# A change to a kernel

A Trainium2 kernel in raw Bass. Each change is traced through the code before it is run; then its result is given, and at the end why.

## The inputs

From the reference program:

~~~python
D_MODEL = 1024
BATCH = 1
SEQ = 256
DEPTH = 2
CHUNK = 64
GDN_HEADS = 8
GDN_DK = 128
GDN_DV = 128
GDN_CONV = 4
GDN_QK = GDN_HEADS * GDN_DK
GDN_V = GDN_HEADS * GDN_DV
GDN_IN = 2 * GDN_QK + 2 * GDN_V + 2 * GDN_HEADS
GDN_DT_MIN = 1e-3
GDN_DT_MAX = 1e-1
S5_GROUP = 16
S5_GROUPS = D_MODEL // S5_GROUP
S5_STATE = 64
S5_DT_MIN = 1e-3
S5_DT_MAX = 1e-1
D_FF = 11 * D_MODEL // 4
N_EXPERTS = 8
TOP_K = 2
D_FF_EXPERT = D_FF // 2
N_EVEN = (DEPTH + 1) // 2
N_ODD = DEPTH // 2
ALPHA = (2 * DEPTH) ** 0.25
BETA_INIT = (8 * DEPTH) ** -0.25
LN_EPS = 1e-5
NORM_EPS = 1e-6
DEPTH_2 = 1
MIX_WIDTH = D_MODEL
POOL_WIDTH = MIX_WIDTH // 2
POOL_WINDOWS = (2, 4, 8, 16)
N_POOL_GROUPS = len(POOL_WINDOWS)
POOL_GROUP = POOL_WIDTH // N_POOL_GROUPS
NA_WIDTH = MIX_WIDTH - POOL_WIDTH
NA_HEAD_DIM = 64
NA_HEADS = NA_WIDTH // NA_HEAD_DIM
GRID_W = 64
WIN_ROWS = 8
WIN_COLS = 16
COL_BLOCK = 16
COL_BAND = 2 * WIN_COLS
N_COL_BLOCKS = GRID_W // COL_BLOCK
D_FF_2 = 4 * D_MODEL
EPS = 1e-6
def setup_inputs(seed=0):
    out = dict(first_inputs(seed))
    for name, value in second_inputs(seed + 1).items():
        if name != "x":
            out[name + "_2"] = value
    return out
def setup_inputs(seed=0):
    import zlib
    import numpy as np
    out = dict(_drawn_inputs(seed))
    spreads = {}
    factors = {'gdn_norm_g': 8.0,
     's5_lam_re': 64.0,
     's5_lam_im': 21.404,
     's5_log_dt': 23.218,
     's5_b_re': 34.46,
     's5_b_im': 4.076,
     's5_c_re': 46.272,
     's5_c_im': 38.592,
     'moe_b_router': 8.0,
     'norm_mix_g_2': 4.599,
     'norm_mlp_g_2': 3.384,
     'final_g_2': 8.265}
    for name, (base, spread) in spreads.items():
        noise = np.random.default_rng([zlib.crc32(name.encode()), seed]).standard_normal(out[name].shape)
        drawn = base * np.exp(spread * noise) if base else spread * noise
        out[name] = jnp.asarray(drawn.astype(out[name].dtype))
    for name, factor in factors.items():
        out[name] = (out[name] * factor).astype(out[name].dtype)
    return out
~~~

## The kernel

This version passes the check below. Parts that the changes do not touch are left out, as marked.

~~~python
from contextlib import ExitStack
import numpy as np
import concourse.bass as bass
from concourse import mybir
P = 128
F32 = mybir.dt.float32
ALU = mybir.AluOpType
ACT = mybir.ActivationFunctionType
AX = mybir.AxisListType.X
SEQ, DM = 256, 1024
NT = SEQ // P
# ... lines 12 to 17 stand in the diff
FF1 = 2 * FE
FC = 2
FF_CHUNKS = FF1 // P // FC
S5_FIRST = 2
S5_TURN_AT = (0, 3, 6)
S5_KERNEL_AT = (1, 4, 7)
EC = 4
EW1, EW2 = FE // EC, DM // EC
EK = KT // EC
# ... lines 27 to 50 left out
def shape_constants():
# ... lines 52 to 67 left out
    for g, w in enumerate(POOLS):
# ... lines 69 to 76 left out
def build(nc, A, out):
    with ExitStack() as ctx:
# ... lines 79 to 82 left out
        xres = sb("xres", [P, NT, DM])
        xT = sb("xT", [P, KT, SEQ])
# ... lines 85 to 91 left out
        def region(off, *dims, parts=P):
            n = int(np.prod(dims))
            ap = arena[0:parts, off:off + n]
            if len(dims) == 1:
                return ap
            names = "abcde"[:len(dims)]
            return ap.rearrange(f"p ({' '.join(names)}) -> p {' '.join(names)}",
                                **{n: d for n, d in zip(names[1:], dims[1:])})
# ... lines 100 to 118 left out
        eps_ln, eps_rms, one_c, zero_c = vec(1), vec(1), vec(1), vec(1)
# ... lines 120 to 128 left out
        w_router = vec(KT, 8)
        chosen = vec(NT, 8)
        place, row_of = vec(NT, 8), vec(NT, 8)
        row_in, gate_else = row_of[:, 0, 0:NT], row_of[:, 1, 0:NT]
        rows_f, gate_of, pool_pad = vec(2, NT), vec(2, NT), vec(1)
        passes_f, scratch1 = vec(1), vec(1)
        passes = ctx.enter_context(nc.sbuf_tensor("passes", [P, 1], mybir.dt.int32))
        token_rows = ctx.enter_context(nc.sbuf_tensor("token_rows", [P, 2 * NT], mybir.dt.int32))
        nmax, psum_p = vec(2, 2), vec(2, 2)
        d_small = vec(PAIRS)
        vrows = xT[0:101, 0, 0:128]
        pre = region(16384, QKV_T, SEQ + CONV - 1)
        qkvT = region(22600, QKV_T, SEQ)
        zT = region(28744, HEADS, SEQ)
        decT = region(30792, 16, P)
        decL = region(32840, 16, P)
        e_row = region(34888, HEADS, P)
        vn = region(35912, NT, HEADS, P)
        s1 = region(37960, HEADS, P)
        zero_rows = region(37960, DM, parts=SLOTS)
# ... lines 149 to 159 left out
        f13 = [region(4096 * i, 2, KT, FC * P) for i in range(2)]
# ... lines 161 to 170 left out
        xg = region(34816, ST, KT, 32)
# ... lines 172 to 176 left out
        y_turn = region(40960, DM, parts=SLOTS)
        back = region(43008, SEQ, parts=SLOTS)
# ... lines 179 to 184 left out
        KD = region(39424, PIECE, P, parts=2 * GC)
        skip = region(40448, 4, GC, parts=2 * GC)
# ... lines 187 to 193 left out
        lam_raw = region(31232, 2, STATE, parts=32)
        lam_raw2 = region(31360, 2, STATE, parts=32)
# ... lines 196 to 206 left out
        t_down = xT[:].rearrange("p a b -> p (a b)")[:, 0:PIECE * 9 * GC]
# ... lines 208 to 212 left out
        hidT = region(2048, KT, SEQ)
# ... lines 214 to 222 left out
        glu = [region(o_, KT, 512) for o_ in (29184, 33280, 8192, 12288)]
# ... lines 224 to 232 left out
        in2 = [region(o_, KT, 512) for o_ in (20480, 24576, 28672, 16384)]
# ... lines 234 to 239 left out
        up2 = [region(16384 + 4096 * c, KT, 512) for c in range(4)]
# ... lines 241 to 257 left out
        x_loaded, const_loaded, vecs_loaded = sem("x_loaded"), sem("const_loaded"), sem("vecs_loaded")
# ... lines 259 to 263 left out
        xt_tr, xt_v, xt_a = sem("x_transposed"), sem("xT_by_vector"), sem("xT_by_scalar")
# ... lines 265 to 268 left out
        in_tile, pre_ready, conv_done, silu_done = sem("in_tile"), sem("pre_ready"), sem("conv_done"), sem("silu_done")
# ... lines 270 to 284 left out
        bb_ready, w_ready, w_tr, w_in, v_ready = sem("bb_ready"), sem("w_ready"), sem("w_tr"), sem("w1t_ready"), sem("v_ready")
# ... lines 286 to 312 left out
        def numbered(keys):
            return {key: i + 1 for i, key in enumerate(keys)}
# ... lines 315 to 345 left out
        def load(eng, key, i, dst, src):
            sent[i] = sent.get(i, 0) + 16
            arrival[key] = (slab[i], sent[i])
            eng.dma_start(dst, src).then_inc(slab[i], 16)
        def arrived(eng, key):
            eng.wait_ge(*arrival[key])
# ... lines 352 to 384 left out
        def s5_w_table(eng_ns, link, j, part, t):
            power, table = s5_factors(slice(PIECE * j, PIECE * (j + 1)), pw_back, SUB, Bb)
# ... lines 387 to 390 left out
        def s5_pool(pool, link):
            for i, name in enumerate(("s5_lam_re", "s5_lam_im")):
                pool.dma_start(lam_raw[:, i], A[name][0, 0:32]).then_inc(s5_loaded, 16)
                pool.dma_start(lam_raw2[:, i], A[name][0, 32:64]).then_inc(s5_loaded, 16)
            for i, name in enumerate(("s5_c_re", "s5_c_im")):
                pool.dma_start(C_raw[:, i], A[name][0].rearrange("(j g) c p -> (g c) j p", j=8)).then_inc(s5_loaded, 16)
            for gh in range(2):
                half = slice(64 * gh, 64 * gh + 64)
                pool.dma_start(dts[half], bass.AP(A["s5_log_dt"].tensor, 32 * gh, [[0, 64], [1, 32]])).then_inc(s5_loaded, 16)
                for i, name in enumerate(("s5_b_re", "s5_b_im")):
                    pool.dma_start(B_raw[half, i], A[name][0, 32 * gh:32 * gh + 32].rearrange("g p c -> p g c")).then_inc(s5_loaded, 16)
            with nc.allow_non_contiguous_dma("1024 values"):
                for gh in range(2):
                    pool.dma_start(d_col[GC * gh:GC * gh + GC], A["s5_d"][0, 512 * gh:512 * gh + 512].rearrange("(a c) -> c a", c=GC)).then_inc(s5_loaded, 16)
# ... lines 405 to 409 left out
            for j in range(NPIECE):
                pr = slice(PIECE * j, PIECE * (j + 1))
                if j:
                    pool.wait_ge(kd_done, 2 * j)
                for gh in range(2):
                    half = slice(64 * gh, 64 * gh + 64)
                    last = nc.gpsimd.tensor_copy(Bbd[half, :, :, GC * gh:GC * gh + GC], Bb[half, :, pr])
                last.then_inc(im_ready, 1)
        def corners(lv):
            n = 1 << lv
            return [(slice(at, at + n), slice(at + n, at + 2 * n)) for at in range(0, P, 2 * n)] if lv >= LEVELS - 2 else []
        def inverse_update(dve, V_, lv, j):
            s = slice(4 * j, 4 * j + 4)
# ... lines 423 to 426 left out
            if corners(lv):
                last.then_inc(lv_pe, 1)
                return
            V_.tensor_tensor(DT[:, s], DT[:, s], four(banks[2 + j % 2]), ALU.subtract).then_inc(lv_pe, 1)
        @block.sync
# ... lines 432 to 443 stand in the diff
                                 zero_rows[:, None, :].broadcast_to((SLOTS, MAX_PASS * EXPERTS + 1, DM))).then_inc(xrow_loaded, 16)
                if b == 0:
                    sp.dma_start(const[:, 1:N_CONST], ident_in[:, 1:N_CONST]).then_inc(const_loaded, 16)
            w1, w3 = (A[f"ffn_w{i}"][0].rearrange("(k p) f -> p k f", p=P) for i in (1, 3))
            w2 = A["ffn_w2"][0]
            def gate_loads(c):
                for f in range(2):
                    half, at = slice(P * f, P * f + P), slice(FC * P * c + P * f, FC * P * c + P * f + P)
# ... lines 452 to 454 left out
                    load(sp, ("ffn_w1", c, f), 4 + c % 2 if f else c % 2, f13[c % 2][:, 0, :, half], w1[:, :, at])
                    load(sp, ("ffn_w3", c, f), 4 + c % 2 if f else c % 2, f13[c % 2][:, 1, :, half], w3[:, :, at])
            def down_load(c):
                load(sp, ("ffn_w2", c), f2_slab[c], f2[c], rows(w2, FC * c, FC))
            def out_load(c):
                load(sp, ("gdn_out", c), 7 + c // 2, out_w[c], rows(A["gdn_w_out"][0], 2 * c, 2))
            sp.wait_ge(in_tile, 24)
# ... lines 462 to 470 left out
            sp.wait_ge(in_tile, 28)
# ... lines 472 to 492 left out
            for c in (6, 7, 8, 9, 10):
                sp.wait_ge(down_done, (1, 2, 4, 5, 6)[c - 6])
                down_load(c)
                if c == 8:
                    load(sp, ("s5_in", 0), 7, s5_in_w[0], rows(A["s5_w_in"][0], 0, 4))
            sp.wait_ge(down_done, 8)
            load(sp, ("s5_in", 1), 8, s5_in_w[1], rows(A["s5_w_in"][0], 4, 4))
# ... lines 500 to 508 left out
            w_glu = A["s5_w_glu"][0].rearrange("(k p) f -> p k f", p=P)
            sp.wait_ge(e_done, 8)
            for i, c in enumerate((0, 2, 1, 3)):
                if i == 2:
                    sp.wait_ge(ys_done, NPIECE)
                load(sp, ("glu", i), i, glu[i], w_glu[:, :, 512 * c:512 * c + 512])
            def expert_loads(e, k, first=False):
                w1e, w3e = (A[f"moe_w{i}"][0][bass.ds(e, 1)].rearrange("e (p k) f -> p (e k) f", p=P) for i in (1, 3))
                w2e = A["moe_w2"][0][bass.ds(e, 1)].rearrange("e (p x) d -> p (e x) d", p=P)
                for s in range(EC):
# ... lines 519 to 523 left out
                    elif s >= EC - 2:
# ... lines 525 to 537 left out
            w_in2 = A["w_in_2"][0].rearrange("(k p) f -> p k f", p=P)
            for i in range(4):
                if i == 3:
                    sp.wait_ge(m_hT, n_more * (ST * EXPERTS) + ST * EXPERTS)
                    sp.dma_start(mix_g, every(A["norm_mix_g_2"], DM)).then_inc(mix_loaded, 16)
                    sp.wait_ge(m_y, n_more * (EXPERTS * (EC + 2)) + EXPERTS * (EC + 2))
                load(sp, ("in2", i), i, in2[i], w_in2[:, :, 512 * i:512 * i + 512])
            for c in range(2):
                load(sp, ("out2", c), 4 + c, out2[c], rows(A["w_out_2"][0], 4 * c, 4))
            sp.wait_ge(p_done, 12)
            w_up = A["w_up_2"][0].rearrange("(k p) f -> p k f", p=P)
            for j in range(16):
                if j >= 4:
                    sp.wait_ge(product, nth_p[4, j - 4])
                if j < 8:
                    load(sp, ("mlp", j), (6, 7, 2, 3)[j % 4], up2[j % 4], w_up[:, :, 512 * j:512 * j + 512])
                else:
                    load(sp, ("mlp", j), (6, 7, 2, 3)[j % 4], down2[j % 4], rows(A["w_down_2"][0], 4 * (j - 8), 4))
            for n in range(NT):
                sp.wait_ge(norm_done, 2 * (13 + n))
                sp.dma_start(out[0, P * n:P * n + P], xres[:, n]).then_inc(out_stored, 16)
            sp.wait_ge(out_stored, 16 * NT)
        @block.gpsimd
        def _(pool):
            count = [0]
            def link(ins):
                count[0] += 1
                ins.then_inc(chain_p, 1)
                pool.wait_ge(chain_p, count[0])
# ... lines 567 to 573 stand in the diff
            pool.dma_start(router_b, every(A["moe_b_router"], 8)).then_inc(small_loaded, 16)
            def norm_load(slot, name, off):
                pool.dma_start(norm_w[:, slot, :], every(A[name], DM, off)).then_inc(normw_loaded, 16)
            nc.gpsimd.memset(pre[:, :, 0:CONV - 1], 0.0).then_inc(v_conv, 1)
            nc.gpsimd.memset(zero_rows, 0.0).then_inc(zero_ready, 1)
            pool.wait_ge(in_tile, 8)
# ... lines 580 to 582 left out
            for j in range(4):
                pool.wait_ge(dec_a, 2 * (j + 1))
                s = slice(4 * j, 4 * j + 4)
# ... lines 586 to 589 left out
            for b in (4, 5):
                pool.wait_ge(pre_ready, 4 * (b + 1))
                s = slice(4 * b, 4 * b + 4)
# ... lines 593 to 600 left out
            arrived(pool, ("ffn_w3", 0, 0))
            arrived(pool, ("ffn_w3", 0, 1))
            pool.wait_ge(in_tile, 32)
# ... lines 604 to 611 left out
            pool.dma_start(w_router, A["moe_w_router"][0].rearrange("(k p) f -> p k f", p=P)).then_inc(small_loaded, 16)
# ... lines 613 to 622 left out
            for i in range(2 * NT):
                pool.indirect_dma_start(slot_rows, bass.IndirectOffsetOnAxis(ap=token_rows[:, i:i + 1], axis=0), xres[:, i % NT], None).then_inc(rows_moved, 16)
# ... lines 625 to 628 left out
            for n in range(NT):
                link(nc.gpsimd.tensor_scalar(xres[:, n], xres[:, n], ALPHA, None, ALU.mult))
            pool.wait_ge(y_stored, n_more * (64 * EXPERTS) + 64 * EXPERTS)
            link(nc.gpsimd.tensor_tensor(pool_pad, zero_c, zero_c, ALU.add))
# ... lines 633 to 636 left out
            link(nc.gpsimd.tensor_tensor(pool_pad, zero_c, zero_c, ALU.add))
# ... lines 638 to 640 left out
            for r in range(4):
                for i in range(4):
                    src = bass.AP(A["rpb_2"].tensor, (7 + i - r) * 31 - 48, [[1, GRID], [15 * 31, AH], [1, GRID]])
                    dst = bias[GRID * (r % 2):GRID * (r % 2) + GRID, r // 2, :, GRID * i:GRID * i + GRID]
                    pool.dma_start(dst, src).then_inc(b2_loaded, 16)
            pool.dma_start(amask, A["shape_mask"]).then_inc(b2_loaded, 16)
            pool.dma_start(poolw, A["shape_pool"].rearrange("(n p) a b -> p n a b", p=P)).then_inc(b2_loaded, 16)
            pool.dma_start(wpool, A["w_pool_2"][0].rearrange("a p b -> p a b")).then_inc(b2_loaded, 16)
# ... lines 649 to 657 left out
        def _(dve):
# ... lines 659 to 664 left out
            for c, val in ((eps_ln, LN_EPS), (eps_rms, EPS), (one_c, 1.0), (zero_c, 0.0)):
                last = V_.memset(c, val)
            last.then_inc(ready, 1)
            seen_xt = [0]
            def take_x(n, at=None):
                j = 3 * n
                bank = at[j % 2] if at else banks[4 + j]
# ... lines 672 to 681 stand in the diff
            link(last)
            dve.wait_ge(small_loaded, 48)
            V_.tensor_tensor(tmp_a, ba[:, :, 8:16], over(dt_b, NT), ALU.add).then_inc(ba_v, 1)
            dve.wait_ge(ba_a, 2)
            dve.wait_ge(ba_v, 1)
# ... lines 687 to 717 left out
            def key_products(j):
# ... lines 719 to 723 left out
                s = slice(4 * j, 4 * j + 4)
# ... lines 725 to 753 left out
            for lv in range(1, LEVELS):
                for j in range(4):
                    s = slice(4 * j, 4 * j + 4)
# ... lines 757 to 790 left out
            def take_o(n):
                for j in (2 * n, 2 * n + 1):
                    dve.wait_ge(o_tr, j + 1)
                    dve.wait_ge(pre_ready, 28 + 4 * (j % 2))
                    hs, ts = slice(4 * (j % 2), 4 * (j % 2) + 4), slice(P * n, P * n + P)
# ... lines 796 to 807 left out
            def statistics(src, scale, n, hf):
                r = xres[:, n, 512 * hf:512 * hf + 512]
# ... lines 810 to 820 left out
            def affine(signal, n):
                dve.wait_ge(normw_loaded, 32 * (signal + 1))
                halves = [xres[:, n, 512 * hf:512 * hf + 512] for hf in range(2)]
# ... lines 824 to 831 left out
            def layer_norm(src, scale, signal, at0=None, at1=None, last=None, between=None):
# ... lines 833 to 836 left out
                take_x(0, at0)
# ... lines 838 to 844 left out
                take_x(1, at1)
# ... lines 846 to 853 left out
            def s5_take_c(i):
                dve.wait_ge(s5_tr, 2 + i)
                for jb in range(8):
                    half = slice(64 * (jb // 4), 64 * (jb // 4) + 64)
# ... lines 858 to 939 left out
            def w_tables(j, parts=(0, 1)):
                if j:
                    dve.wait_ge(w_tr, 4 * j)
                for part in parts:
                    s5_w_table(V_, link, j, part, t_down if j else t_up).then_inc(w_ready, 1)
                    dve.wait_ge(w_ready, 2 * j + part + 1)
            def s5_pieces(c):
# ... lines 947 to 949 left out
                elif c == S5_FIRST + 1:
                    s5_multiples(range(5, 9))
                    s5_reduced()
                elif c == S5_FIRST + 2:
                    s5_take_c(1)
                elif c == S5_FIRST + 4:
                    s5_powers()
                elif c == S5_FIRST + 5:
                    s5_ratio()
                elif c == S5_FIRST + 6:
                    dve.wait_ge(s5_read, 3)
                    s5_input_table()
                elif c > S5_FIRST + 6:
                    w_tables(0, (c - S5_FIRST - 7,))
            a11, a12, a21, a22 = (xT[:, 4 * k:4 * k + 4, P * n:P * n + P] for n in range(2) for k in range(2))
            dve.wait_ge(xt_v, 2 * seen_xt[0])
            dve.wait_ge(xt_a, 2 * seen_xt[0])
# ... lines 967 to 972 left out
            def f_sum(i, c):
                b11, b12, b21, b22 = f_blocks(c)
                if i == "1":
                    arrived(dve, ("ffn_w3", c, 0))
                    arrived(dve, ("ffn_w3", c, 1))
# ... lines 978 to 980 left out
                elif i == "2":
# ... lines 982 to 984 left out
                elif i == "3":
# ... lines 986 to 1033 left out
            def v_tables(j):
                for part in range(2):
                    s5_v_table(V_, link, slice(PIECE * j, PIECE * (j + 1)), part, t_down).then_inc(v_ready, 1)
# ... lines 1037 to 1078 left out
            for j in range(NPIECE):
                pr = slice(PIECE * j, PIECE * (j + 1))
# ... lines 1081 to 1120 left out
            def last_quarters():
                rank_experts(0)
                flat = stats[:].rearrange("p n a b -> p (n a b)")
                for i, bank in enumerate((banks[7], banks[5])):
                    r, v = (t[:, 1, 512 + 256 * i:768 + 256 * i] for t in (xres, gsig))
# ... lines 1126 to 1191 left out
            with dve.Fori(0, n_more * EXPERTS + (EXPERTS - 1)) as k:
                inner_rows(k)
                dve.wait_ge(xrow_loaded, k * 64 + 80)
                V_.transpose(xg[:, :, :], xrow[:, :, :].rearrange("p t (f x) -> p t x f", x=KT)).then_inc(xg_ready, 2)
# ... lines 1196 to 1201 left out
            for c, weight in ((0, gate_of[:, 1]), (1, gate_else)):
                for n in range(NT):
                    if c:
                        dve.wait_ge(y_fetched[n], 16)
                    elif n == 0:
                        dve.wait_ge(rows_moved, 96)
                    for hf in range(2):
                        half = slice(512 * hf, 512 * hf + 512)
                        if c:
                            dve.wait_ge(x_mixed, 2 * n + hf + 1)
                        V_.scalar_tensor_tensor(xres[:, n, half], y_rows[c][:, n, half], weight[:, n:n + 1], xres[:, n, half], ALU.mult, ALU.add).then_inc(x_mixed, 1)
            for t, bank in enumerate((banks[6], banks[7], banks[4])):
# ... lines 1214 to 1221 left out
            def rms_norm(n, dst, weight, loaded, count):
# ... lines 1223 to 1225 left out
                V_.scalar_tensor_tensor(dst[:, n], xres[:, n], rstd[:, n:n + 1], weight, ALU.mult, ALU.mult).then_inc(norm_done, 2)
            def add_products(n, done, count):
                for hf in range(2):
                    dve.wait_ge(done, count(hf))
                    v = xres[:, n, 512 * hf:512 * hf + 512]
# ... lines 1231 to 1240 left out
            take_x(0)
            affine(3, 1)
            rms_norm(1, h2n, mix_g, mix_loaded, 16)
            take_x(1)
# ... lines 1245 to 1280 left out
            def weight_sums(j):
                arrived(dve, ("mlp", j))
# ... lines 1283 to 1308 left out
            take_x(0)
            add_products(1, y_done, lambda hf: 8 + hf + 3)
            rms_norm(1, h2n, norm_w[:, 1], normw_loaded, 160)
            take_x(1, (banks[0], banks[1]))
            dve.wait_ge(xt_v, 2 * seen_xt[0])
            dve.wait_ge(xt_a, 2 * seen_xt[0])
            input_sums(1, xT, x_sums, 4)
# ... lines 1316 to 1355 left out
            x11, x12, x21, x22 = (xres[:, n, 512 * hf:512 * hf + 512] for n in range(NT) for hf in range(2))
# ... lines 1357 to 1371 left out
            rms_norm(0, xres, norm_w[:, 0], normw_loaded, 160)
# ... lines 1373 to 1380 left out
            rms_norm(1, xres, norm_w[:, 0], normw_loaded, 160)
        @block.scalar
        def _(act):
# ... lines 1384 to 1388 left out
                act.wait_ge(chain_a, count[0])
            seen_xt = [0]
            def take_x(n, at=None):
                j = n + 1
                bank = at[j % 2] if at else banks[4 + j]
                act.wait_ge(xt_tr, 4 * seen_xt[0] + j + 1)
# ... lines 1395 to 1400 stand in the diff
                act.wait_ge(ba_v, 1)
                link(A_(tmp_b, tmp_a, ACT.Abs, bias=zero_c))
                link(A_(tmp_b, tmp_b, ACT.Exp, bias=zero_c, scale=-1.0))
                A_(a_log, a_log, ACT.Exp, bias=zero_c).then_inc(ba_a, 1)
                A_(tmp_b, tmp_b, ACT.Ln, bias=one_c).then_inc(ba_a, 1)
                link(A_(beta, ba[:, :, 0:8], ACT.Sigmoid, bias=zero_c))
            def decays():
                for j in range(4):
                    act.wait_ge(dec_v, j + 1)
                    for t, s in ((decL, -1.0), (decT, 1.0)):
                        v = t[:, 4 * j:4 * j + 4].rearrange("p a b -> p (a b)")
                        A_(v, v, ACT.Exp, bias=zero_c, scale=s).then_inc(dec_a, 1)
                for j in range(2):
                    A_(e_row[:, 4 * j:4 * j + 4].rearrange("p a b -> p (a b)"), banks[6 + j][:, :], ACT.Exp, bias=zero_c).then_inc(dec_a, 1)
                A_(neg_eg, gc[:, 1], ACT.Exp, bias=zero_c).then_inc(dec_a, 1)
                act.wait_ge(gc_ready, 1)
                A_(kdf, tmp_a[:, 0], ACT.Exp, bias=zero_c).then_inc(dec_a, 1)
            def take_silu(b):
                act.wait_ge(conv_done, b + 1) if b < 4 else act.wait_ge(v_conv, b - 2)
                t = qkvT[:, 4 * b:4 * b + 4].rearrange("p a b -> p (a b)")
                A_(t, t, ACT.Silu, bias=zero_c).then_inc(silu_done, 1)
            def take_z(m):
                act.wait_ge(in_tile, m + 1)
                A_(zT[:, m - QKV_T], z_bank[m][:, 0:SEQ], ACT.Silu, bias=zero_c).then_inc(pre_ready, 1)
            act.wait_ge(vec_ok, 1)
            def take_tile(m):
                act.wait_ge(in_tile, m + 1)
# ... lines 1428 to 1430 left out
                nc.scalar.copy(pre[:, m, CONV - 1:], src).then_inc(pre_ready, 1)
            def take_squares(b):
                take_silu(b)
                act.wait_ge(silu_done, b + 1)
                for i in (2 * b, 2 * b + 1):
                    A_(sq[:, i], qkvT[:, 2 * i:2 * i + 2, :].rearrange("p a b -> p (a b)"), ACT.Square, bias=zero_c).then_inc(sq_ready, 1)
# ... lines 1437 to 1449 left out
            for i in range(4 * (LEVELS - 2)):
                j = i % 4
                act.wait_ge(d_tr, 5 + i)
                nc.scalar.copy(D[:, 4 * j:4 * j + 4], four(banks[4 + j % 2])).then_inc(d_evac, 1)
# ... lines 1454 to 1463 left out
            def mean_squares(n):
                act.wait_ge(rec, 6 * (n + 1))
                for h in range(HEADS):
                    last = A_(squared[:, h], four(banks[2 + h // 4])[:, h % 4], ACT.Square, bias=zero_c, scale=q_scale[:, n, h:h + 1],
# ... lines 1468 to 1483 left out
            take_x(0)
            layer_norm(1)
            take_x(1)
# ... lines 1487 to 1489 left out
            def take_w(j, ri):
# ... lines 1491 to 1494 left out
                for h4 in range(2):
                    act.wait_ge(w_tr, 4 * j + 2 * ri + h4 + 1)
                    nc.scalar.copy(W1T[:, ri, PIECE * j + 4 * h4:PIECE * j + 4 * h4 + 4], four(banks[6 + h4])).then_inc(w_in, 1)
            def f_keep(i, c, bank, dst, name, free=None):
# ... lines 1499 to 1501 left out
                nc.scalar.copy(dst, pair(bank)).then_inc(mlp_a, 1)
            def f_silu_first(c):
                act.wait_ge(mlp_v, nth_v["c11", "f", c])
                A_(f_c11[:, 0], f_c11[:, 0], ACT.Silu, bias=zero_c).then_inc(mlp_a, 1)
            def f_silu_others(c):
                act.wait_ge(mlp_v, nth_v["c22", "f", c])
                v = f_cb[:, 0].rearrange("p n b -> p (n b)")
                A_(v, v, ACT.Silu, bias=zero_c).then_inc(mlp_a, 1)
# ... lines 1510 to 1512 left out
                A_(f_c21[:, 0], banks[c % 2][:, 0:P], ACT.Silu, bias=zero_c)
                nc.scalar.copy(f_c21[:, 1], banks[c % 2][:, P:2 * P]).then_inc(mlp_a, 1)
            f_keep("1", 0, banks[0], f_p1, "p1")
            for c in range(FF_CHUNKS):
# ... lines 1517 to 1523 left out
                if c == S5_FIRST - 1:
                    act.wait_ge(s5_loaded, 16 * 14)
                    A_(dts, dts, ACT.Exp, bias=zero_c).then_inc(s5_in, 1)
                if c == S5_FIRST + 2:
                    act.wait_ge(s5_v, 1)
                    A_(pw_mag, pw_mag, ACT.Exp, bias=zero_c)
                    A_(sc[0], z[:, 0], ACT.Tanh, bias=zero_c, scale=0.5)
                if c == S5_FIRST + 3:
                    A_(pw_ang, pw_ang, ACT.Sin, bias=zero_c)
                    A_(sin_b, sin_b, ACT.Sin, bias=zero_c).then_inc(s5_a, 1)
# ... lines 1534 to 1540 left out
            take_x(0)
            layer_norm(1)
            take_x(1, (banks[4], banks[5]))
            store_kernel(NPIECE - 1)
            for i in (1, 3):
                act.wait_ge(u_done, i + 1)
                nc.scalar.copy(u_r[:, :, 2 * i:2 * i + 2], by_group(banks[i])).then_inc(ur_a, 1)
            for j in (1, 3):
                act.wait_ge(u_tr, j + 1)
                nc.scalar.copy(U[:, 4 * j:4 * j + 4].rearrange("p a b c -> p (a b c)"), banks[4 + j][:, :]).then_inc(u_a, 1)
            for j in range(NPIECE):
                for ri in range(2):
                    act.wait_ge(e_done, 2 * j + ri + 1)
                    src = banks[(2 * j + ri) % 4][:, :].rearrange("p (a b c) -> p a b c", a=8, b=2)
                    for gh in range(2):
                        half = slice(64 * gh, 64 * gh + 64)
                        last = nc.scalar.copy(E[half, ri, 8 * j:8 * j + 8], src[half, :, gh])
                    last.then_inc(e_read, 1)
            def take_y(j):
# ... lines 1560 to 1562 left out
                nc.scalar.copy(y_sb[:, j % 2].rearrange("p s (d c) -> p d s c", c=GC),
                               banks[4 + j % 2][:, :].rearrange("p (d s c) -> p d s c", d=4, s=SUB)).then_inc(ys_read, 1)
            def take_hid(j):
                act.wait_ge(yt_done, j + 1)
                src = banks[6 + j % 2][:, :].rearrange("p (b a g n) -> p a g b n", b=4, a=2, g=2)
                for s2 in range(2):
                    for a2 in range(2):
                        dst = hidT[64 * a2:64 * a2 + 64, j::4].rearrange("p g (n b s) -> p g s b n", b=4, s=2)
                        A_(dst[:, :, s2], src[64 * s2:64 * s2 + 64, a2], ACT.Gelu, bias=zero_c[64 * s2:64 * s2 + 64]).then_inc(hid_ready, 1)
# ... lines 1572 to 1576 left out
            for n in range(NT):
                for hf in range(2):
                    for i, bank in ((0, banks[7]), (1, banks[5])) if n == hf == 1 else ():
                        act.wait_ge(glu_done, 8 + i)
                        A_(gsig[:, 1, 512 + 256 * i:768 + 256 * i], bank[:, 0:256], ACT.Sigmoid, bias=zero_c).then_inc(sig_done, 1)
# ... lines 1582 to 1584 left out
                    A_(gsig[:, n, 512 * hf:512 * hf + 512], banks[4 + 2 * hf + n][:, :], ACT.Sigmoid, bias=zero_c).then_inc(sig_done, 1)
                layer_norm(n)
                take_x(n, (banks[4], banks[5 if n else 6]))
            act.wait_ge(route_read, 1)
            A_(gate, gate, ACT.Exp, bias=zero_c)
            A_(etop[:, :, 1], etop[:, :, 0], ACT.Exp, bias=zero_c).then_inc(route_a, 1)
# ... lines 1591 to 1595 left out
            def gates_of_experts(k):
                for t in range(ST):
                    act.wait_ge(m_up, at(k, 6, 2 * t + 1))
                    A_(msil[:, t], banks[2 * t][:, 0:EW1], ACT.Silu, bias=zero_c).then_inc(m_sil, 1)
            with act.Fori(0, n_more * EXPERTS + (EXPERTS - 1)) as k:
# ... lines 1601 to 1605 left out
                for i, (t, bank) in enumerate(((0, banks[6]), (2, banks[4]))):
                    act.wait_ge(m_y, k * (EC + 2) + EC + t)
                    nc.scalar.copy(ysb[:, t], bank[:, 0:EW2]).then_inc(m_yread_a, 1)
# ... lines 1609 to 1615 left out
            for t, bank in enumerate((banks[6], banks[7], banks[4])):
                act.wait_ge(m_y, at(None, EC + 2, EC + t))
                for q in (0, 1):
                    last = nc.scalar.copy(y_turn[32 * t:32 * t + 32, EW2 * q:EW2 * q + EW2], bank[32 * q:32 * q + 32, 0:EW2])
                last.then_inc(m_yread_a, 1)
            def mean_square(n):
                link(A_(region(39936 + 1024 * n, 1024), xres[:, n], ACT.Square, bias=zero_c, accum_out=mv[:, n, 1:2]))
                A_(rstd[:, n:n + 1], mv[:, n, 1:2], ACT.Sqrt, bias=eps_rms, scale=1.0 / DM).then_inc(norm_a, 1)
            for n in range(NT):
# ... lines 1625 to 1627 left out
                take_x(n)
# ... lines 1629 to 1631 left out
            def take_turned(hp):
                for kt in range(2):
# ... lines 1634 to 1636 left out
                    nc.scalar.copy(probT[:, kt].rearrange("p a b -> p (a b)"), banks[4 + kt][:, :]).then_inc(pt_read, 1)
# ... lines 1638 to 1649 left out
            for n in range(NT):
                vector_step()
                mean_square(n)
                take_x(n, (banks[0], banks[1]) if n else None)
            def keep(c, i, bank, dst):
                act.wait_ge(product, nth_p[i, c])
                nc.scalar.copy(dst[c % 2], bank[c % 2][:, 0:2 * P]).then_inc(mlp_a, 1)
            def last_block(c):
# ... lines 1658 to 1660 left out
                A_(c21, x_bank[c % 2][:, 0:2 * P], ACT.Relu, bias=zero_c).then_inc(mlp_a, 1)
                act.wait_ge(mlp_a, nth_a["c21", c])
                A_(mT[:, 4 * c:4 * c + 2, P:2 * P], c21.rearrange("p (a b) -> p a b", a=2), ACT.Square, bias=zero_c).then_inc(mlp_a, 1)
            keep(0, 1, x_bank, p1_copy)
            keep(1, 1, x_bank, p1_copy)
            for c in range(8):
# ... lines 1667 to 1671 left out
                elif c < 7:
# ... lines 1673 to 1679 left out
        def _(pe):
# ... lines 1681 to 1690 left out
            def turn_x(src, n, normed=None, at=None):
                for j in (2 * n, 2 * n + 1):
                    if normed is not None:
                        pe.wait_ge(norm_done, 2 * normed + j + 1)
                    bank = at[j % 2] if at else banks[4 + j]
                    for i in range(4):
                        c = 4 * (j % 2) + i
                        last = transpose(four(bank)[:, i], src[:, n, P * c:P * c + P])
                    last.then_inc(xt_tr, 1)
                turned[0] += 1
            def need_x():
                pe.wait_ge(xt_v, turned[0])
                pe.wait_ge(xt_a, turned[0])
            def t_form(bank, w, m, x=xT, at=0):
                for k in range(KT):
                    last = mm(bank[:, at:at + SEQ], w[:, k, P * m:P * m + P], x[:, k, :], start=(k == 0), stop=(k == KT - 1))
                return last
            def half_form(bank, w, m, n, at=0):
                for k in range(KT):
                    last = mm(bank[:, at + P * n:at + P * n + P], w[:, k, P * m:P * m + P], xT[:, k, P * n:P * n + P], start=(k == 0), stop=(k == KT - 1))
                return last
            def token_major(bank, x, w, n, k0=0, total=KT):
                nk = w.shape[1]
                for k in range(nk):
# ... lines 1715 to 1725 stand in the diff
                for n in range(NT):
                    last = token_major(banks[6 + n][:, 0:16], xT, w_ba, n)
                last.then_inc(ba_done, 1)
            def cumulated_g():
                pe.wait_ge(g_ready, 1)
# ... lines 1731 to 1737 left out
            def square_sums(n):
                if n == 0:
                    pe.wait_ge(sq_ready, 8)
                    pe.wait_ge(dec_v, 4)
                tiles = sq[:].rearrange("p i (h s) -> p i h s", h=2)
                for q in range(4):
                    at = P * n + 32 * q
                    last = mm(banks[5 - n][32 * q:32 * q + 32, :], mat(C_ONE)[:, 0:32], tiles[:, :, :, at:at + 32], start=True, stop=True)
# ... lines 1746 to 1752 stand in the diff
                    if m >= 3:
                        pe.wait_ge(pre_ready, m - 2)
                elif m < 24:
                    bank = banks[6 + m % 2]
# ... lines 1757 to 1762 stand in the diff
                pe.wait_ge(pre_ready, 16)
                if j >= 2:
                    pe.wait_ge(kq_read, j - 1)
                for b in range(4 * j, 4 * j + 4):
                    n, h = b // 8, b % 8
# ... lines 1768 to 1860 left out
            def each(j, bank, pairs, sem_=rec):
                for h in range(4 * j, 4 * j + 4):
                    terms = pairs(h)
                    for t, (lhsT, rhs) in enumerate(terms):
# ... lines 1865 to 1894 left out
            def out_product(n, hf):
                pe.wait_ge(o_ready, 2 * n + 2)
                for c in range(4):
                    arrived(pe, ("gdn_out", 0 if c < 2 else 3))
                    if n and hf and c == 2:
                        turn_x(xres, 0, 0)
# ... lines 1901 to 1913 left out
            need_x()
            def s5_transposes(step):
                if step == 0:
                    pe.wait_ge(s5_loaded, 16 * 14)
                    for gh, raw in enumerate((lam_raw, lam_raw2)):
# ... lines 1919 to 1925 left out
                for jb in range(8):
                    half = slice(64 * (jb // 4), 64 * (jb // 4) + 64)
                    last = transpose(banks[7 - i][half, P * (jb % 4):P * (jb % 4) + P], C_raw[:, i, jb])
                last.then_inc(s5_tr, 1)
            def s5_turn(j, ri):
# ... lines 1931 to 1934 left out
                for h4 in range(2):
                    if ri:
                        pe.wait_ge(w_in, 4 * j + h4 + 1)
                    elif j:
# ... lines 1939 to 1942 left out
            def s5_kernel(j, i):
                pe.wait_ge(v_ready, 2 * j + 2)
                pe.wait_ge(im_ready, j + 1)
                pe.wait_ge(w_in, 4 * j + 2 + i + 1)
# ... lines 1947 to 1952 left out
            def ffn_product(i, c):
# ... lines 1954 to 1956 left out
                a11, a12, a21, a22 = (xT[:, 4 * k:4 * k + 4, P * n:P * n + P] for n in range(2) for k in range(2))
                def summed(nth):
                    pe.wait_ge(first_sums, nth) if c == 0 else pe.wait_ge(t_sums, nth_t[str(nth), c])
                if i == "1":
                    arrived(pe, ("ffn_w3", c, 0))
# ... lines 1962 to 1964 left out
                elif i == "2":
# ... lines 1966 to 1968 left out
                elif i == "5":
# ... lines 1970 to 1974 left out
                elif i == "6":
# ... lines 1976 to 1979 left out
                elif i == "3":
# ... lines 1981 to 1983 left out
                elif i == "7":
# ... lines 1985 to 2001 left out
            def down_ready(c):
                arrived(pe, ("ffn_w2", c))
# ... lines 2004 to 2007 left out
            turn_x(xres, 1, 0)
            ffn_product("2", 1)
            need_x()
# ... lines 2011 to 2050 left out
            for n, hf in ((0, 0), (0, 1), (1, 0), (1, 1)):
                down_part(last_c - 1, n, hf)
                if n and hf:
                    turn_x(xres, 0, 2)
# ... lines 2055 to 2061 left out
            turn_x(xres, 1, 2, (banks[4], banks[5]))
            need_x()
            x_sub = xT[:].rearrange("p k (n s) -> p k s n", s=SUB)
            for s in range(SUB):
                for k in range(KT):
                    if s == 0:
                        arrived(pe, ("s5_in", k // 4))
                    w = s5_in_w[k // 4][:, k % 4]
                    for q in range(4):
                        last = mm(banks[s // 2][32 * q:32 * q + 32, 256 * (s % 2):256 * (s % 2) + 256], x_sub[:, k, s], w[:, 256 * q:256 * q + 256],
                                  start=(k == 0), stop=(k == KT - 1))
# ... lines 2073 to 2076 left out
            pe.wait_ge(w_in, 16)
# ... lines 2078 to 2094 left out
            def y_piece(j):
# ... lines 2096 to 2099 left out
                for d in range(4):
                    dst = four(banks[4 + j % 2])[:, d]
                    for ri in range(2):
                        for a2 in range(2):
                            pr = PIECE * j + 4 * a2 + d
                            for gh in range(2):
                                half = slice(64 * gh, 64 * gh + 64)
# ... lines 2107 to 2131 left out
            def glu_product(n, hf, c):
                arrived(pe, ("glu", 2 * hf + c))
                for i, k in enumerate((0, 4, 1, 5, 2, 6, 3, 7)):
                    if hf == n == c == 0 and k == 3:
                        pe.wait_ge(hid_ready, 16)
                    last = mm(banks[4 * c + 2 * hf + n][:, :], hidT[:, k, P * n:P * n + P], glu[2 * hf + c][:, k], start=(i == 0), stop=(i == KT - 1))
# ... lines 2138 to 2143 left out
            turn_x(xres, 0, 4, (banks[4], banks[6]))
            glu_product(1, 1, 0)
            need_x()
            pe.wait_ge(small_loaded, 64)
            token_major(banks[0][:, 0:8], xT, w_router, 0).then_inc(route_done, 1)
            for i, bank in enumerate((banks[7], banks[5])):
                if i:
                    pe.wait_ge(sig_done, 3)
                arrived(pe, ("glu", 3))
                for k in range(KT):
                    last = mm(bank[:, 0:256], hidT[:, k, P:2 * P], glu[3][:, k, 256 * i:256 * i + 256], start=(k == 0), stop=(k == KT - 1))
                last.then_inc(glu_done, 1)
            def gather(i, n):
                pe.wait_ge(routed, n + 1)
                for c in range(4):
                    last = mm(banks[6 + i][:, SLOTS * c:SLOTS * c + SLOTS], xres[:, n, 4 * i + c:DM:KT], pick[:, n],
# ... lines 2160 to 2166 left out
            turn_x(xres, 1, 4, (banks[4], banks[5]))
# ... lines 2168 to 2171 left out
            token_major(banks[2][:, 0:8], xT, w_router, 1).then_inc(route_done, 1)
# ... lines 2173 to 2234 left out
            token_major(banks[0][:, :], xT, in2[0], 0).then_inc(p_done, 1)
# ... lines 2236 to 2240 left out
            token_major(banks[1][:, :], xT, in2[0], 1).then_inc(p_done, 1)
# ... lines 2242 to 2251 left out
            for n in range(NT):
                pe.wait_ge(p_read_a, n + 1)
                token_major(banks[4 + n][:, :], xT, in2[3], n).then_inc(p_done, 1)
# ... lines 2255 to 2436 left out
~~~

## The check

Each version is built for the chip and then run in the instruction-level simulator with its race detector on. The run must end, and the outputs must be finite and agree with the reference within bounds. A version can fail by a data race, a semaphore race, a deadlock, NaN or inf, wrong values, a read of memory that it has not written, or a refusal by the build. The simulator fills memory that was never written with NaN and refuses most reads of bytes that still belong to an earlier tile.

## Change 1, to the kernel above

~~~diff
--- before.py
+++ after.py
@@ -12,6 +12,7 @@
 KT = DM // P
 HEADS, DK = 8, 128
 CONV = 4
+FIRST_PIECES = (slice(0, P), slice(P, 2 * P), slice(2 * P, 4 * P))
 QKV_T = 3 * HEADS
 FE = 1408
 FE_T = FE // P
@@ -432,12 +433,16 @@
         def _(sp):
             ident_in = A["shape_const"].rearrange("p (a b) -> p a b", b=P)
             sp.dma_start(const[:, 0:1], ident_in[:, 0:1]).then_inc(x_loaded, 16)
-            sp.dma_start(xres[:], A["x"][0].rearrange("(n p) d -> p n d", p=P)).then_inc(x_loaded, 16)
+            sp.dma_start(xres[:, 0], A["x"][0, 0:P]).then_inc(x_loaded, 16)
+            load(sp, "x_second", 7, xres[:, 1], A["x"][0, P:2 * P])
             w_in = A["gdn_w_in"][0].rearrange("(k p) f -> p k f", p=P)
+            for i, piece in enumerate(FIRST_PIECES):
+                load(sp, ("gdn_in", 0, i), 4 + i, region(0, KT, 512)[:, :, piece], w_in[:, :, piece])
             for b in range(8):
                 if b >= 4:
                     sp.wait_ge(in_tile, 4 * (b - 3))
-                load(sp, ("gdn_in", b), b % 4, region(4096 * (b % 4), KT, 512), w_in[:, :, 512 * b:512 * b + 512])
+                if b:
+                    load(sp, ("gdn_in", b), b % 4, region(4096 * (b % 4), KT, 512), w_in[:, :, 512 * b:512 * b + 512])
                 if b == 4:
                     sp.wait_ge(zero_ready, 1)
                     sp.dma_start(slots.rearrange("a s d -> s a d"),
@@ -567,7 +572,7 @@
             pool.dma_start(vrows[0:96], A["gdn_conv_w"][0].rearrange("j (t p) -> (j t) p", p=P)).then_inc(vecs_loaded, 16)
             pool.dma_start(vrows[96:97], A["gdn_norm_g"]).then_inc(vecs_loaded, 16)
             pool.dma_start(vrows[97:101], A["pool_scale_2"][0].rearrange("(t p) -> t p", p=P)).then_inc(vecs_loaded, 16)
-            pool.wait_ge(x_loaded, 32)
+            arrived(pool, "x_second")
             pool.dma_start(region(38984, KT, 16), A["gdn_w_in"][0].rearrange("(k p) f -> p k f", p=P)[:, :, 4096:4112]).then_inc(ba_w_loaded, 16)
             pool.dma_start(a_log, every(A["gdn_a_log"], 8)).then_inc(small_loaded, 16)
             pool.dma_start(dt_b, every(A["gdn_dt_bias"], 8)).then_inc(small_loaded, 16)
@@ -672,10 +677,10 @@
                 dve.wait_ge(xt_tr, 4 * seen_xt[0] + j + 1)
                 V_.tensor_copy(xT[:, 4 * (j % 2):4 * (j % 2) + 4, P * n:P * n + P], four(bank)).then_inc(xt_v, 1)
                 seen_xt[0] += n
+            take_x(0)
+            take_x(1)
             dve.wait_ge(vec_tr, 1)
             V_.tensor_copy(vecT, banks[3][:, 0:101]).then_inc(vec_ok, 1)
-            take_x(0)
-            take_x(1)
             dve.wait_ge(ba_done, 1)
             for n in range(NT):
                 last = V_.tensor_copy(ba[:, n], banks[6 + n][:, 0:16])
@@ -1395,6 +1400,7 @@
                 nc.scalar.copy(xT[:, 4 * (j % 2):4 * (j % 2) + 4, P * n:P * n + P], four(bank)).then_inc(xt_a, 1)
                 seen_xt[0] += n
             act.wait_ge(ready, 1)
+            nc.scalar.copy(pool_pad, zero_c)
             take_x(0)
             take_x(1)
             def gates():
@@ -1715,11 +1721,13 @@
                     last = mm(bank, x[:, k0 + k, P * n:P * n + P], w[:, k], start=(k0 + k == 0), stop=(k0 + k == total - 1))
                 return last
             pe.wait_ge(x_loaded, 32)
+            turn_x(xres, 0)
+            arrived(pe, "x_second")
+            turn_x(xres, 1)
             pe.wait_ge(vecs_loaded, 48)
             transpose(banks[3][:, 0:101], vrows).then_inc(vec_tr, 1)
-            turn_x(xres, 0)
-            turn_x(xres, 1)
-            need_x()
+            pe.wait_ge(xt_v, 1)
+            pe.wait_ge(xt_a, 2)
             def gate_product():
                 w_ba = region(38984, KT, 16)
                 pe.wait_ge(ba_w_loaded, 16)
@@ -1746,7 +1754,9 @@
                 last.then_inc(ss_ready, 1)
             def in_product(m):
                 b = m // 4
-                if m % 4 == 0:
+                if m < 3:
+                    arrived(pe, ("gdn_in", 0, m))
+                elif m % 4 == 0:
                     arrived(pe, ("gdn_in", b))
                 if m < 16:
                     bank = banks[m % 3]
@@ -1757,6 +1767,13 @@
                     pe.wait_ge(dec_a, 10) if m < 18 else pe.wait_ge(pre_ready, m - 1)
                 else:
                     bank = z_bank[m]
+                if m == 0:
+                    for k in range(KT):
+                        if k == KT // 2:
+                            need_x()
+                        last = mm(bank[:, 0:SEQ], region(0, KT, 512)[:, k, 0:P], xT[:, k, :], start=(k == 0), stop=(k == KT - 1))
+                    last.then_inc(in_tile, 1)
+                    return
                 t_form(bank, region(4096 * (b % 4), KT, 512), m % 4).then_inc(in_tile, 1)
             def key_product(j):
                 pe.wait_ge(silu_done, 3 + j % 2)
~~~

### Trace

**Step 1. Hunks in order.**
1. Constants: `FIRST_PIECES` gives column slices 0:128, 128:256 and 256:512.
2. Sync queue: x arrives as two DMAs, `xres[:, 0]` on `x_loaded` and `xres[:, 1]` on slab 7 under key `"x_second"`. Weight block 0 is loaded as three pieces on slabs 4, 5, 6 under `("gdn_in", 0, i)`; the b = 0 load under `("gdn_in", 0)` is gone.
3. Gpsimd queue: `pool.wait_ge(x_loaded, 32)` becomes `arrived(pool, "x_second")`.
4. Vector queue: `take_x(0)` and `take_x(1)` move ahead of the `vec_tr` wait and the `vecT` copy. Touches `xT`, banks 4 and 7, bank 3.
5. Scalar queue: new `nc.scalar.copy(pool_pad, zero_c)`.
6. Tensor queue: both `turn_x` calls move ahead of the `vecs_loaded` wait and the `vrows` transpose; `need_x()` becomes `xt_v` ≥ 1 and `xt_a` ≥ 2.
7. `in_product`: waits per piece for m < 3, and a split k loop for m = 0.

**Step 2. x load counts.** `x_loaded` receives 16 from `const[:, 0:1]` and 16 from `xres[:, 0]`, so `pe.wait_ge(x_loaded, 32)` requires both in full. That covers `turn_x(xres, 0)`, which reads `xres[:, 0]` and the identity. `arrived(pe, "x_second")` waits for slab 7 to reach 16, the first count that slab sends, before `turn_x(xres, 1)`. The sync block is written first, so the `arrival` key exists when the other blocks look it up. Closed.

**Step 3. Weight pieces.** `region(0, KT, 512)[:, :, piece]` covers columns 0:128, 128:256 and 256:512, which tile block 0 completely. Product m = 0 waits for piece 0, m = 1 for piece 1, m = 2 for piece 2. For m = 3, `elif m % 4 == 0` is false, but its columns 384:512 lie in piece 2, already awaited by m = 2 on the same queue. At m = 4 the key `("gdn_in", 1)` is still loaded, since `if b:` is true. Slabs 0 to 3 now simply start one load later for b = 0, and `sent` keeps the counts. Closed by `slice(2 * P, 4 * P)`.

**Step 4. xT evacuation counts.** `turn_x(xres, 0)` raises `xt_tr` to 1 (j = 0, bank 4) and 2 (j = 1, bank 5); `turn_x(xres, 1)` raises it to 3 (bank 6) and 4 (bank 7).
- Vector, n = 0: j = 0, waits for 1, reads bank 4, writes `xT[:, 0:4, 0:128]`.
- Vector, n = 1: j = 3, waits for 4, reads bank 7, writes `xT[:, 4:8, 128:256]`.
- Scalar, n = 0: j = 1, waits for 2, reads bank 5, writes `xT[:, 4:8, 0:128]`.
- Scalar, n = 1: j = 2, waits for 3, reads bank 6, writes `xT[:, 0:4, 128:256]`.

After `xt_v` ≥ 1 and `xt_a` ≥ 2, everything except `xT[:, 4:8, 128:256]` is written. Product m = 0 reads k = 0..3 first, all present, and calls `need_x()` at k = 4, which asks for `xt_v` ≥ 2. The split wait is right for m = 0, and later products come behind it on the queue. Where `gate_product` is called is left out, so its reads are not judged.

**Step 5. The moved vector copies against `vrows`.** Does any other live data sit where `take_x(0)` now writes early? The unchanged declaration is `vrows = xT[0:101, 0, 0:128]`. It is therefore partitions 0 to 100, k = 0, columns 0 to 127 of `xT`. By step 4, the vector's first copy writes `xT[:, 0:4, 0:128]`, which contains all of `vrows`.

Formerly the order was closed: the PE waited for `vecs_loaded` ≥ 48 and transposed `vrows`, incrementing `vec_tr`; the vector did `dve.wait_ge(vec_tr, 1)` before its `take_x(0)`. The three `vrows` DMAs and the PE's read both preceded the overwrite.

Now the vector's `take_x(0)` waits only for `xt_tr` ≥ 1, raised by the last transpose of `turn_x(xres, 0)`, j = 0. That transpose waits for `x_loaded` ≥ 32 and for nothing about `vrows`. The three `pool.dma_start(vrows[...]).then_inc(vecs_loaded, 16)` writes run on another queue. On the printed lines nothing orders them with the vector's write: two writers to the same bytes.

**Step 6. The reader's side.** Even if the DMAs happen to land early, the PE reads `vrows` after both turns: `transpose(banks[3][:, 0:101], vrows).then_inc(vec_tr, 1)`. Between `turn_x(xres, 0)` and that read, its printed waits are `"x_second"` and `vecs_loaded`; neither is raised by the vector. The new `pe.wait_ge(xt_v, 1)` comes after the read. So the vector write of `xT[:, 0:4, 0:128]` and the PE read of `xT[0:101, 0, 0:128]` have no order either way. The vector's own `vec_tr` wait now stands after the copies, so it cannot protect them. The Trainium skill's architecture overview says the engines run in parallel and synchronise only through semaphores, so no queue position helps here.

The left-out lines 659 to 664 of the vector block stand before `take_x`. A wait there on `vecs_loaded` could order the DMAs, but no wait there could order the PE's later read of `vrows`, since that read follows the very transposes whose count releases the copy, with `vec_tr` its only printed signal.

**Step 7. Consequence in values.** If the copy comes first, `vecT` would hold x columns in place of convolution weights, norm gains and pool scales. If a DMA lands after the copy, `xT` k = 0 is spoiled for the input projection. Both are finite, and both are downstream of the unordered accesses.

**Step 8. Remaining places.** `pool_pad` gets a scalar write after `act.wait_ge(ready, 1)`, so `zero_c` is already written by the vector; both are SBUF [P, 1] operands, legal for ScalarE. The gpsimd writes to `pool_pad` come after `y_stored`, far downstream of scalar work. Bank 3 is written by the PE and read behind `vec_tr`; banks 4 to 7 serve the turns, so there is no new bank sharing among them. `vec_ok` is still raised after the vector's copies, and scalar waits for it only after its own `take_x` calls, so no wait cycle appears.

**Step 9. Weighing.** The load splitting and the staged `xT` waits hold. The reordering overwrites the `vrows` alias with no edge to its DMA writers or its PE reader. The missing edge with the PE reader exists on every schedule, so the race detector should report it before the outputs are compared; wrong values rank second. The forecast is a data race on `xT[0:101, 0, 0:128]`.

Verdict before the run: it fails with a data race (chance of passing: 4 in 100).

### Result

The version failed with a data race.

~~~text
RaceCondition: Single-core race (core 0)
WRITE(xT) without proper synchronization with prior op WRITE(xT) that updates vecs_loaded to 16, but this WRITE only waited on vecs_loaded >= 0. The prior op is SDMA packets on SWDGE queue 0 (qPoolDynamic) engines 0,1,2,3,4,5,6,7,8,9,10,11,12,13,14,15 (#0 on engine 0).
Prior Instruction I-419 :  PL DMACopy out=[dt.float32@xT_set:[[2048, 96], [1, 128]]] in=[dt.float32@gdn_conv_w_set:[[128, 96], [1, 128]]] queue=qPoolDynamic mode=Copy oob_is_err=True cce_op=AluOpType.bypass single_packet=False ant_dge_precooked=False  update:S[vecs_loaded]+=16
Current Instruction I-616 : DVE TensorCopy wait:S[x_transposed]>=1 out=[dt.float32@xT_set:[[2048, 128], [256, 4], [1, 128]]] in=[dt.float32@bank4_set:[[512, 128], [1, 512]]]  update:S[xT_by_vector]++1
~~~

## Trying a fix

Steps 5 and 6 found this fault. I-419 is the 96-row `gdn_conv_w` DMA raising `vecs_loaded` to 16; I-616 is `take_x(0)`, waiting only for `x_transposed` ≥ 1. Separate bytes for `vrows` keep the early turns and also free the PE read; a restored wait would delay them.

~~~diff
--- before.py
+++ after.py
@@ -138,5 +138,5 @@
         nmax, psum_p = vec(2, 2), vec(2, 2)
         d_small = vec(PAIRS)
-        vrows = xT[0:101, 0, 0:128]
+        vrows = region(22600, P, parts=101)
         pre = region(16384, QKV_T, SEQ + CONV - 1)
         qkvT = region(22600, QKV_T, SEQ)
~~~

Now `vrows` shares bytes with the first half of `qkvT[:, 0]`, not with `xT`. The convolutions that fill `qkvT` need `vecT` or `pre_ready`, which scalar raises behind `vec_ok`, so those writes should follow the PE read. The shape stays 101 by 128. The risks are a left-out early alias of offset 22600, and the left-out place of the `gate_product` call, which lost the full `need_x()`. Bank 3 looks covered by `vec_ok`. Passing is likely. Chance of passing: 83 in 100.

The patched version passed the check.

The run confirms that 22600 is free early enough: `vrows` shares bytes with `qkvT[:, 0]` there, and no race was reported. That the convolutions write `qkvT` only after the PE read rested partly on left-out lines. The patch cures the fault, keeps the early turns and adds no wait. It gives up no part of the change. The try says that a restored wait would delay the early turns; on the printed lines, the vector's `vec_tr` wait put back ahead of `take_x(0)` would delay the vector's copies and the work behind them, not the tensor engine's turns. The place of the `gate_product` call is still not shown. The patched version was not run on a chip.

## Why change 1 failed

The rule is the one the check applies: an overlapping write on another engine or queue must be ordered, by a wait or a chain of waits, after the write and the read that have to come before it, and a second name for the bytes does not change this. In the passing kernel the vector's `dve.wait_ge(vec_tr, 1)` ahead of `take_x(0)` protected both, and so did `take_x(0)`'s own wait for `xt_tr` ≥ 1, because the PE's turns then stood behind its `vecs_loaded` wait and the `vrows` transpose.

A chip would be open to harm as well (not run): the Trainium skill's architecture overview says engines synchronise only through semaphores.

The trace in hindsight. The forecast was right, by the true cause. Step 5 decided it: it computed that `vrows` lies inside the vector's first copy and that only `xt_tr` is awaited. Step 9 put the PE reader first as the edge the detector should report, while the message reports the DMA write. Step 6's reader pair is not named there, but the printed lines show it, and the patched version separates both pairs.

Step 3 is false in "Slabs 0 to 3 now simply start one load later for b = 0": only slab 0 loses a load, its first being `("gdn_in", 4)`; slabs 1 to 3 keep b = 1 to 3. Step 8 is false in the "still" of "`vec_ok` is still raised after the vector's copies": before the change it was raised ahead of both `take_x` calls. Step 6 is false in "no wait there could order the PE's later read of `vrows`": on the printed lines the tensor engine reaches `vec_tr` without any count from the vector, so a wait on `vec_tr` there would order that read.

The doubt over the left-out vector lines is settled by the message's `vecs_loaded >= 0`. Where `gate_product` is called stayed unseen; the passing run reported no race there.

To carry over. When a wait is moved behind a copy, look up whether the copy's destination is also another name's storage, and check that every load into and read of that alias that must come first is still ordered before the copy, directly or through a chain of waits, and that every later one is ordered after it.
